# A change to a kernel

A Trainium2 kernel in Tile for eight cores. Each change is traced through the code before it is run; then its result is given, and at the end why.

## The inputs

From the reference program:

~~~python
D_MODEL = 2048
BATCH = 1
SEQ = 256
DEPTH = 2
HEAD_DIM = 128
N_HEADS = D_MODEL // HEAD_DIM
N_SB_HEADS = N_HEADS // 2
N_FOX_HEADS = N_HEADS - N_SB_HEADS
Q_BLOCK = 128
POOL_WINDOWS = (2, 4, 8, 16)
N_POOL_GROUPS = len(POOL_WINDOWS)
POOL_GROUP = D_MODEL // N_POOL_GROUPS
D_FF = ((int(8 * D_MODEL / 3) + 255) // 256) * 256
CONV_WIDTH = 3
N_MOD = 6
EPS = 1e-6
N_ATTN_LAYERS = (DEPTH + 1) // 2
N_POOL_LAYERS = DEPTH // 2
kernel_name = "stickbreak_fox_pool_convffn_adaln"
_drawn_inputs = setup_float32
def setup_float32(seed: int = 0) -> dict:
    key = jax.random.key(0)
    ks = jax.random.split(key, 16)
    n = jax.random.normal
    D, F2 = D_MODEL, 2 * D_FF
    return {
        "x": n(ks[0], (BATCH, SEQ, D), jnp.float32),
        "c": n(ks[1], (BATCH, D), jnp.float32),
        "w_mod": n(ks[2], (DEPTH, D, N_MOD * D), jnp.float32) * (0.5 * D ** -0.5),
        "b_mod": n(ks[3], (DEPTH, N_MOD * D), jnp.float32) * 0.02,
        "norm_gain": 1.0 + 0.1 * n(ks[4], (DEPTH, 2, D), jnp.float32),
        "w_attn_in": n(ks[5], (N_ATTN_LAYERS, D, 3 * D + N_FOX_HEADS), jnp.float32) * D ** -0.5,
        "b_forget": jax.random.uniform(ks[6], (N_ATTN_LAYERS, N_FOX_HEADS), jnp.float32, 1.0, 4.0),
        "w_attn_out": n(ks[7], (N_ATTN_LAYERS, D, D), jnp.float32) * D ** -0.5,
        "w_pool": n(ks[8], (N_POOL_LAYERS, N_POOL_GROUPS, POOL_GROUP, POOL_GROUP), jnp.float32) * POOL_GROUP ** -0.5,
        "pool_scale": 1.0 + 0.1 * n(ks[9], (N_POOL_LAYERS, D), jnp.float32),
        "w_up": n(ks[10], (DEPTH, D, F2), jnp.float32) * D ** -0.5,
        "conv_w": n(ks[11], (DEPTH, CONV_WIDTH, F2), jnp.float32) * CONV_WIDTH ** -0.5,
        "conv_b": n(ks[12], (DEPTH, F2), jnp.float32) * 0.02,
        "w_down": n(ks[13], (DEPTH, D_FF, D), jnp.float32) * D_FF ** -0.5,
        "final_gain": 1.0 + 0.1 * n(ks[14], (D,), jnp.float32),
    }
def setup_float32(seed=0):
    import zlib
    import numpy as np
    out = dict(_drawn_inputs(seed))
    spreads = {}
    factors = {'conv_b': 7.199}
    for name, (base, spread) in spreads.items():
        noise = np.random.default_rng([zlib.crc32(name.encode()), seed]).standard_normal(out[name].shape)
        drawn = base * np.exp(spread * noise) if base else spread * noise
        out[name] = __import__('jax').numpy.asarray(drawn.astype(out[name].dtype))
    for name, factor in factors.items():
        out[name] = (out[name] * factor).astype(out[name].dtype)
    return out
def setup_inputs():
    return {k: jnp.asarray(v).astype(jnp.bfloat16) for k, v in setup_float32(0).items()}
~~~

## The kernel

This version passes the check below.

~~~python
import ml_dtypes
import numpy as np
from concourse import bass, mybir
F32 = mybir.dt.float32
BF = mybir.dt.bfloat16
ACT = mybir.ActivationFunctionType
OP = mybir.AluOpType
AX = mybir.AxisListType
GROUPS = [list(range(8))]
D = 2048
KT = 16
FF = 5632
HID = 704
C0 = 384
C1 = HID - C0
EPS = 1e-6
NEG = -1e30
DEPTH_IN_FLIGHT = 3
WM = 6
UP_ORDER = (0, 1, 2, 5, 3, 4)
def input_shard_spec():
    eight = ("core_a", "core_b", "hbm")
    return {
        "x": (None, None, eight),
        "w_attn_out": (None, None, eight),
        "w_pool": (None, ("core_a", "core_b"), None, "hbm"),
        "w_down": (None, eight, None),
    }
def _tables():
    i = np.arange(128)
    bf = ml_dtypes.bfloat16
    common = np.zeros((128, 3, 128), np.float32)
    common[:, 0] = np.eye(128)
    common[:, 1] = np.where(i[:, None] >= i[None, :], NEG, 0.0)
    common[:, 2] = np.where(i[None, :] > i[:, None], NEG, 0.0)
    upper = np.where(i[:, None] >= i[None, :], -1.0, 0.0).astype(np.float32)
    band = np.zeros((8, 128, 3, 128), np.float32)
    per = np.zeros((8, 128, 8 + 256 + 128), np.float32)
    sel = np.zeros((8, 8, 256), np.float32)
    t = np.arange(256)
    for r in range(8):
        w = (2, 4, 8, 16)[r // 2]
        lag = i[None, :] - i[:, None]
        inside = ((lag >= 0) & (lag < w)).astype(np.float32)
        band[r, :, 0] = inside - np.diag(np.minimum(i + 1, w))
        band[r, :, 1] = inside - w * np.eye(128)
        band[r, :, 2] = ((lag + 128 >= 0) & (lag + 128 < w)).astype(np.float32)
        stick = 1.0 if r < 4 else 0.0
        per[r, :, 0] = 1.0 - stick
        per[r, :, 1] = 0.0 if r < 4 else NEG
        per[r, :, 2 + r // 2] = 1.0
        per[r, :, 8:264] = 1.0 / np.minimum(t + 1, w)
        per[r, :, 264:] = upper
        for h in range(2):
            sel[r, 2 * (r % 4) + h, h * 128 : h * 128 + 128] = 1.0
    return common.astype(bf), per, band.astype(bf), sel
def kernel(tc, ins, outs):
    nc = tc.nc
    out = outs[0]
    with (
        tc.sbuf_pool(name="cst", bufs=1) as cst,
        tc.sbuf_pool(name="wts", bufs=1) as wts,
        tc.sbuf_pool(name="tmp", bufs=2) as tmp,
        tc.psum_pool(name="psm", bufs=2) as psm,
        tc.manual_schedule(engines={mybir.EngineType.PE, mybir.EngineType.Activation, mybir.EngineType.DVE, mybir.EngineType.Pool}),
    ):
        common_np, fl_np, band_np, sel_np = _tables()
        t_common = nc.inline_tensor(common_np, "t_common")
        t_fl = nc.inline_tensor(fl_np, "t_fl")
        t_band = nc.inline_tensor(band_np, "t_band")
        t_sel = nc.inline_tensor(sel_np, "t_sel")
        nc.scalar.preload_act_table_set("natural_log_exp_and_others")
        pid = nc.sync.partition_id()
        pid_a = nc.scalar.partition_id()
        pid_g = nc.gpsimd.partition_id()
        pid_t = nc.tensor.partition_id()
        spare = ["ms"]
        def ps(tag, dt=F32, whole=False):
            tag = "ms" if whole and tag == "dn" else {"dn": "ms", "ms": spare[0]}.get(tag, tag)
            bufs = 4
            return psm.tile([128, 512 if dt == F32 else 1024], dt, tag=tag, bufs=bufs, name=f"ps_{tag}")
        bulk = []
        def load(dst, src, behind=None):
            ins_ = nc.sync.dma_start(out=dst, in_=src)
            if behind is not None:
                tc.add_manual_dep(
                    ins_.ins,
                    behind.ins.name,
                    mybir.DependencyInfo(mybir.DependencyClass.Sync, mybir.DependencyReason.SCHED_ONLY),
                    reason="let the exchange go first",
                )
            bulk.append(ins_)
            if len(bulk) > DEPTH_IN_FLIGHT:
                tc.add_manual_dep(
                    ins_.ins,
                    bulk[-1 - DEPTH_IN_FLIGHT].ins.name,
                    mybir.DependencyInfo(mybir.DependencyClass.Sync, mybir.DependencyReason.SCHED_ONLY),
                    reason="pace",
                )
            return ins_
        w_mod = [ins["w_mod"][l].rearrange("(k p) c -> p k c", p=128) for l in range(2)]
        def load_mod(l, j, behind=None):
            parts = []
            for q in range(2):
                w = wts.tile([128, 8, 256], BF, tag="wm", bufs=WM, name="wm")[:]
                load(w, w_mod[l][:, q * 8 : q * 8 + 8, bass.ds(pid * 256 + j * D, 256)], behind)
                parts.append(w)
            return parts
        x_tok = cst.tile([128, 2, 256], BF, name="x_tok")
        nc.scalar.dma_start(out=x_tok[:], in_=ins["x"][0].rearrange("(b p) c -> p b c", p=128))
        common = cst.tile([128, 3, 128], BF, name="common")
        nc.scalar.dma_start(out=common[:], in_=t_common[:])
        c_rows = cst.tile([16, 128], BF, name="c_rows")
        nc.scalar.dma_start(out=c_rows[:], in_=ins["c"][0, :].rearrange("(k p) -> k p", p=128))
        vec_rows = cst.tile([16, 256], BF, name="vec_rows")
        late_rows = cst.tile([2, 256], BF, name="late_rows")
        own_a = pid_a * 256
        nc.scalar.dma_start(
            out=vec_rows[0:12, :], in_=ins["b_mod"].rearrange("l (j c) -> (l j) c", c=D)[:, bass.ds(own_a, 256)]
        )
        nc.scalar.dma_start(
            out=vec_rows[12:16, :], in_=ins["norm_gain"].rearrange("l n c -> (l n) c")[:, bass.ds(own_a, 256)]
        )
        ident = common[:, 0, :]
        mask_s = common[:, 1, :]
        mask_f = common[:, 2, :]
        wm01 = load_mod(0, 1)
        wm00 = load_mod(0, 0)
        mean_w = cst.tile([128, 1], BF, name="mean_w")
        nc.vector.memset(mean_w[:], 1.0 / D)
        ones8 = cst.tile([8, 128], F32, name="ones8")
        nc.vector.memset(ones8[:], 1.0)
        neg_ones = cst.tile([128, 128], F32, name="neg_ones")
        nc.vector.memset(neg_ones[:], -1.0)
        eps_t = cst.tile([128, 1], F32, name="eps_t")
        nc.vector.memset(eps_t[:], EPS)
        one_t = cst.tile([128, 1], F32, name="one_t")
        nc.vector.memset(one_t[:], 1.0)
        class Block:
            def __init__(self, bufs, cut=1):
                n = len(bufs) * cut
                self.cm = tc.collective(replica_groups=GROUPS, shared_outs=[b[:] for b in bufs], sems=n)
                self.cc = self.cm.__enter__()
                size = 8 * 264 // cut
                self.bufs = bufs if cut == 1 else [b[:, i * size : i * size + size] for b in bufs for i in range(cut)]
                self.n = 0
            def send(self, dst, src, **pattern):
                recv = self.cc.sems[self.n]
                self.n += 1
                inc = self.cc.remote_dma_broadcast_einops(dst, src, remote_sem=recv, **pattern)
                self.cc.wait_inc(recv, inc, acquire=[dst])
                return dst
            def gather(self, src, width):
                flat = self.bufs[self.n][:, 0 : 8 * width]
                words = flat.bitcast(F32).rearrange("p (r f) -> p r f", r=8)
                self.send(words, src.bitcast(F32), repeat="R p f -> S p R f")
                return flat.rearrange("p (r f) -> p r f", r=8)
            def alltoall(self, src, width=256):
                g = self.bufs[self.n][:, 0 : 8 * width].rearrange("p (r f) -> p r f", r=8)
                return self.send(g, src, rearrange="R p S f -> S p R f")
            def close(self):
                assert self.n == len(self.bufs)
                self.cm.__exit__(None, None, None)
        def gx(n):
            return [tmp.tile([128, 8 * 264], BF, tag="gx", bufs=8, name=f"gx{i}") for i in range(n)]
        ss_all = cst.tile([128, 8, 2], F32, name="ss_all")
        blk = Block([ss_all, *gx(2)])
        ss = cst.tile([128, 2], F32, name="ss")
        for b in range(2):
            sq0 = tmp.tile([128, 256], F32, tag="ws", name="sq0", bufs=1)
            nc.scalar.activation(sq0[:], x_tok[:, b, :], ACT.Square, scale=float(D) ** -0.5, accum_out=ss[:, b : b + 1])
        blk.send(ss_all[:], ss[:], repeat="R p t -> S p R t")
        with tc.issue_after(blk.cc.last_trigger.ins):
            nc.gpsimd.dma_start(out=late_rows[0:1, :], in_=ins["pool_scale"][:, bass.ds(pid_g * 256, 256)])
            nc.gpsimd.dma_start(out=late_rows[1:2, :], in_=ins["pool_scale"][:, bass.ds(pid_g * 256, 256)])
            final_row = cst.tile([128, 256], BF, name="final_row")
            nc.gpsimd.dma_start(
                out=final_row[:],
                in_=ins["final_gain"][bass.ds(pid_g * 256, 256)].rearrange("(o c) -> o c", o=1).to_broadcast([128, 256]),
            )
            fl = cst.tile([128, 392], F32, name="fl")
            nc.gpsimd.dma_start(out=fl[:], in_=t_fl[bass.ds(pid_g, 1)].rearrange("a p f -> (a p) f"))
            sel = cst.tile([8, 256], F32, name="sel")
            nc.gpsimd.dma_start(out=sel[:], in_=t_sel[bass.ds(pid_g, 1)].rearrange("a p f -> (a p) f"))
            bfor = cst.tile([8, 1], BF, name="bfor")
            nc.gpsimd.dma_start(out=bfor[:], in_=ins["b_forget"][0, :].rearrange("(h o) -> h o", o=1))
            wf = cst.tile([128, KT, 8], BF, name="wf")
            nc.gpsimd.dma_start(
                out=wf[:], in_=ins["w_attn_in"][0][:, 3 * D : 3 * D + 8].rearrange("(k p) c -> p k c", p=128)
            )
            cv_rows = wts.tile([8, 2, HID], BF, tag="wmix", name="cv_rows")
            for src, row, n in ((ins["conv_w"].rearrange("l t c -> (l t) c"), 0, 6), (ins["conv_b"], 6, 2)):
                nc.gpsimd.dma_start(
                    out=cv_rows[row : row + n], in_=src.rearrange("a (s c) -> a s c", s=2)[:, :, bass.ds(pid_g * HID, HID)]
                )
            band = cst.tile([128, 3, 128], BF, name="band")
            nc.gpsimd.dma_start(out=band[:], in_=t_band[bass.ds(pid_g, 1)].rearrange("a p b f -> (a p) b f"))
            wd0 = wts.tile([128, 6 * D], BF, tag="wd0", bufs=1, name="wdn")
            nc.gpsimd.memset(wd0[64:128, 5 * D :], 0.0)
        not_stick = fl[:, 0:1]
        stick_bias = fl[:, 1:2]
        inv_count = fl[:, 8:264]
        upper = fl[:, 264:392]
        x = cst.tile([128, 2, 256], F32, name="x")
        px = ps("ms", BF)
        for b in range(2):
            for k in range(2):
                nc.tensor.transpose(
                    px[:, k * 256 + b * 128 : k * 256 + b * 128 + 128], x_tok[:, b, k * 128 : k * 128 + 128], ident
                )
        nc.vector.tensor_copy(x[:], px[:, 0:512].rearrange("p (k t) -> p k t", k=2))
        pv = ps("ms", BF)
        nc.tensor.transpose(pv[:, 36:52], c_rows[:], ident[0:16, 0:16])
        cvec = cst.tile([128, 16], F32, name="cvec")
        nc.vector.tensor_copy(cvec[:], pv[:, 36:52])
        cond = cst.tile([128, 16], BF, name="cond")
        ce = tmp.tile([128, 16], F32, name="ce", bufs=1)
        nc.scalar.activation(ce[:], cvec[:], ACT.Exp, scale=-1.0)
        nc.vector.tensor_scalar(ce[:], ce[:], 1.0, None, OP.add)
        nc.vector.reciprocal(ce[:], ce[:])
        nc.vector.tensor_tensor(cond[:], cvec[:], ce[:], OP.mult)
        def columns(rows, n, name):
            pv2 = ps("ms", BF)
            for k in range(2):
                nc.tensor.transpose(pv2[:, k * n : k * n + n], rows[:, k * 128 : k * 128 + 128], ident[0:n, 0:n])
            v = cst.tile([128, 2, n], F32, name=name)
            nc.vector.tensor_copy(v[:], pv2[:, 0 : 2 * n].rearrange("p (k v) -> p k v", k=2))
            return v
        def do_mod(l, j, parts):
            pm = ps("ms")
            for mt in range(2):
                for k in range(KT):
                    nc.tensor.matmul(
                        pm[:, mt : mt + 1],
                        parts[k // 8][:, k % 8, mt * 128 : mt * 128 + 128],
                        cond[:, k : k + 1],
                        start=(k == 0),
                        stop=(k == KT - 1),
                    )
            if not vec_box:
                vec_box.append(columns(vec_rows, 16, "vec"))
            vec = vec_box[0]
            res = cst.tile([128, 2], F32, name=f"mod{l}{j}")
            nc.vector.tensor_tensor(res[:], pm[:, 0:2], vec[:, :, l * 6 + j], OP.add)
            return res
        def mod(l, j):
            return do_mod(l, j, load_mod(l, j))
        def gain_of(l, n, sc):
            vec = vec_box[0]
            res = cst.tile([128, 2], F32, name=f"gain{l}{n}")
            nc.vector.scalar_tensor_tensor(res[:], sc[:], 1.0, vec[:, :, 12 + l * 2 + n], OP.add, OP.mult)
            return res
        def minus(v, name):
            res = cst.tile([128, 2], F32, name=name)
            nc.vector.tensor_scalar(res[:], v[:], -1.0, None, OP.mult)
            return res
        def half_of(t, hf):
            return t[:, :, hf * 128 : hf * 128 + 128]
        big = wts.tile([128, 6 * D], BF, tag="shared", bufs=1, name="wqkv")
        wqkv = big[:].rearrange("p (j k c) -> p j k c", j=3, k=KT)
        w_in = ins["w_attn_in"][0].rearrange("(k p) c -> p k c", p=128)
        def load_qkv(j, behind=None):
            for q in range(2):
                load(
                    wqkv[:, j, q * 8 : q * 8 + 8, :],
                    w_in[:, q * 8 : q * 8 + 8, bass.ds(pid * 256 + j * D, 256)],
                    behind,
                )
        load_qkv(0)
        vec_box = []
        gain = gain_of(0, 0, do_mod(0, 1, wm01))
        ssum = cst.tile([128, 2], F32, name="ssum0")
        nc.vector.tensor_reduce(ssum[:], ss_all[:].rearrange("p r t -> p t r"), axis=AX.X, op=OP.add)
        diag0 = tmp.tile([128, 2, 128], F32, tag="ws", name="diag0", bufs=1)
        for b in range(2):
            nc.vector.tensor_scalar(diag0[:, b, :], ident, ssum[:, b : b + 1], None, OP.mult)
        p2 = ps("ms")
        nc.tensor.matmul(p2[:, 0:256], neg_ones[:], diag0[:].rearrange("p b t -> p (b t)"), start=True, stop=True)
        rstd = cst.tile([128, 256], F32, name="rstd")
        nc.scalar.activation(rstd[:], p2[:, 0:256], ACT.Ln, bias=eps_t[:], scale=-1.0)
        nc.scalar.activation(rstd[:], rstd[:], ACT.Exp, scale=-0.5)
        sh = do_mod(0, 0, wm00)
        hh = {}
        for hf in range(2):
            tok = slice(hf * 128, hf * 128 + 128)
            xn = tmp.tile([128, 2, 128], F32, tag="part", name="xn")
            nc.vector.tensor_tensor(
                xn[:], half_of(x, hf), rstd[:, tok].unsqueeze(1).to_broadcast([128, 2, 128]), OP.mult
            )
            h = tmp.tile([128, 2, 128], BF, tag="sq", name="h")
            for k in range(2):
                last = nc.vector.tensor_scalar(
                    h[:, k, :], xn[:, k, :], gain[:, k : k + 1], sh[:, k : k + 1], OP.mult, OP.add
                )
            g = blk.gather(h[:].rearrange("p k t -> p (k t)"), 256)
            hh[hf] = g.rearrange("p r (k t) -> p (r k) t", k=2)
        blk.close()
        load_qkv(1, last)
        load_qkv(2)
        wm02 = load_mod(0, 2)
        wm04 = load_mod(0, 4)
        k_sb = cst.tile([128, 2, 256], BF, name="k_sb")
        v_sb = cst.tile([128, 2, 256], BF, name="v_sb")
        neg_f = cst.tile([8, 256], F32, name="neg_f")
        bfor32 = cst.tile([8, 1], F32, name="bfor32")
        nc.vector.tensor_copy(bfor32[:], bfor[:])
        ident32 = cst.tile([128, 128], F32, name="ident32")
        nc.vector.tensor_copy(ident32[:], ident)
        cv_mix = cst.tile([8, 128], BF, name="cv_mix")
        for s in range(2):
            nc.vector.tensor_copy(cv_mix[:, s * 64 : s * 64 + 64], cv_rows[:, s, 640:704])
        def softplus(dst, z, shape):
            a = tmp.tile(shape, F32, tag="spa", name=f"spa{shape[0]}", bufs=1)
            nc.scalar.activation(a[:], z, ACT.Abs)
            nc.scalar.activation(a[:], a[:], ACT.Exp, scale=-1.0)
            nc.scalar.activation(a[:], a[:], ACT.Ln, bias=one_t[0 : shape[0], :])
            nc.vector.scalar_tensor_tensor(dst, z, 0.0, a[:], OP.max, OP.add)
        blk = Block(gx(4))
        oo = {}
        def values(hf):
            h = hh[hf]
            pvv = ps("up")
            for k in range(KT):
                nc.tensor.matmul(
                    pvv[:, 0:256], h[:, k, :], wqkv[:, 2, k, :], start=(k == 0), stop=(k == KT - 1)
                )
            nc.vector.tensor_copy(v_sb[:, hf, :], pvv[:, 0:256])
        def attention(hf):
            h = hh[hf]
            nk = hf + 1
            n = 2 * nk * 128
            nkk = nk * 128
            q_sb = tmp.tile([128, 2, 128], BF, name="q_sb")
            def project(j):
                pq = ps("up")
                for hd in range(2):
                    for k in range(KT):
                        nc.tensor.matmul(
                            pq[:, hd * 128 : hd * 128 + 128],
                            wqkv[:, j, k, hd * 128 : hd * 128 + 128],
                            h[:, k, :],
                            start=(k == 0),
                            stop=(k == KT - 1),
                        )
                return pq[:, 0:256].rearrange("p (h t) -> p h t", h=2)
            nc.scalar.activation(q_sb[:], project(0), ACT.Copy, scale=128.0**-0.5)
            yield
            pf = ps("ms")
            for k in range(KT):
                nc.tensor.matmul(pf[0:8, 0:128], wf[:, k, :], h[:, k, :], start=(k == 0), stop=(k == KT - 1))
            zn = tmp.tile([8, 128], F32, tag="y0", name="zn")
            nc.vector.tensor_scalar(zn[:], pf[0:8, 0:128], bfor32[:], -1.0, OP.add, OP.mult)
            spf = tmp.tile([8, 128], F32, tag="y1", name="spf")
            softplus(spf[:], zn[:], [8, 128])
            nc.vector.tensor_tensor_scan(
                neg_f[:, hf * 128 : hf * 128 + 128],
                ones8[:],
                spf[:],
                0.0 if hf == 0 else neg_f[:, 127:128],
                OP.mult,
                OP.add,
            )
            yield
            nc.vector.tensor_copy(half_of(k_sb, hf), project(1))
            yield
            def scores(p, sp4):
                for hd in range(2):
                    for kb in range(nk):
                        dst = p[:, (hd * nk + kb) * 128 : (hd * nk + kb) * 128 + 128]
                        nc.tensor.matmul(
                            dst,
                            k_sb[:, hd, kb * 128 : kb * 128 + 128],
                            q_sb[:, hd, :],
                            start=True,
                            stop=(sp4 is None and kb < hf),
                        )
                        if kb == hf:
                            nc.tensor.matmul(dst, ident, mask_s, start=False, stop=(sp4 is None))
                        if sp4 is not None:
                            if kb + 1 < nk:
                                nc.tensor.matmul(dst, neg_ones[:], sp4[:, hd, kb + 1, :], start=False, stop=False)
                            nc.tensor.matmul(dst, upper[:], sp4[:, hd, kb, :], start=False, stop=True)
            zs = ps("ms")
            scores(zs, None)
            lg = ps("ms")
            for hd in range(2):
                dst = lg[:, hd * nkk : hd * nkk + nkk]
                nc.tensor.matmul(dst, q_sb[:, hd, :], k_sb[:, hd, 0:nkk], start=True, stop=False)
                nc.tensor.matmul(dst, sel[:, hd * 128 : hd * 128 + 128], neg_f[:, 0:nkk], start=False, stop=False)
                nc.tensor.matmul(dst[:, hf * 128 : hf * 128 + 128], ident, mask_f, start=False, stop=True)
            sp = tmp.tile([128, n], F32, tag="part", name=f"sp{hf}")
            softplus(sp[:], zs[:, 0:n], [128, n])
            mx = tmp.tile([128, 2], F32, name="mx")
            nc.vector.tensor_reduce(mx[:], lg[:, 0:n].rearrange("p (h k) -> p h k", h=2), axis=AX.X, op=OP.max)
            nc.vector.tensor_scalar(mx[:], mx[:], -1.0, None, OP.mult)
            pe = tmp.tile([128, n], F32, tag="part", name=f"pe{hf}")
            sm = tmp.tile([128, 2], F32, name="sm")
            for hd in range(2):
                nc.scalar.activation(
                    pe[:, hd * nkk : hd * nkk + nkk],
                    lg[:, hd * nkk : hd * nkk + nkk],
                    ACT.Exp,
                    bias=mx[:, hd : hd + 1],
                    accum_out=sm[:, hd : hd + 1],
                )
            nc.vector.reciprocal(sm[:], sm[:])
            nc.vector.tensor_scalar(sm[:], sm[:], not_stick, None, OP.mult)
            pn = tmp.tile([128, n], BF, tag="pn", name=f"pn{hf}", bufs=1)
            for hd in range(2):
                nc.vector.tensor_scalar(
                    pn[:, hd * nkk : hd * nkk + nkk], pe[:, hd * nkk : hd * nkk + nkk], sm[:, hd : hd + 1], None, OP.mult
                )
            yield
            zr = ps("ms")
            scores(zr, sp[:].rearrange("p (h b t) -> p h b t", h=2, b=nk))
            ws = tmp.tile([128, n], BF, tag="ws", name=f"ws{hf}", bufs=1)
            nc.scalar.activation(ws[:], zr[:, 0:n], ACT.Exp, bias=stick_bias)
            yield
            pt = ps("ms", BF)
            for i in range(2 * nk):
                nc.tensor.transpose(pt[:, i * 128 : i * 128 + 128], pn[:, i * 128 : i * 128 + 128], ident)
            wfx = tmp.tile([128, n], BF, tag="wfx", name=f"wfx{hf}", bufs=1)
            nc.vector.tensor_copy(wfx[:], pt[:, 0:n])
            yield
            po = ps("up")
            for hd in range(2):
                dst = po[:, hd * 128 : hd * 128 + 128]
                mm = [(w, kb) for w in (ws, wfx) for kb in range(nk)]
                for i, (w, kb) in enumerate(mm):
                    nc.tensor.matmul(
                        dst,
                        v_sb[:, kb, hd * 128 : hd * 128 + 128],
                        w[:, (hd * nk + kb) * 128 : (hd * nk + kb) * 128 + 128],
                        start=(i == 0),
                        stop=(i == len(mm) - 1),
                    )
            o = tmp.tile([128, 256], BF, tag="sq", name="o")
            nc.vector.tensor_copy(o[:], po[:, 0:256])
            oo[hf] = blk.gather(o[:], 256).rearrange("p r (k t) -> p (r k) t", k=2)
        def step(gen, n=1):
            for _ in range(n):
                next(gen, None)
        wm03 = load_mod(0, 3)
        wo = wts.tile([128, KT, 256], BF, tag="wo", name="wo")
        w_out = ins["w_attn_out"][0].rearrange("(k p) c -> p k c", p=128)
        for q in range(2):
            load(wo[:, q * 8 : q * 8 + 8, :], w_out[:, q * 8 : q * 8 + 8, :])
        def tap(l, t, mt):
            c = mt * 8 + (l * 3 + t if t < 3 else 6 + l)
            return cvv[:, c : c + 1]
        def residual(hf, p, g):
            for k in range(2):
                xv = x[:, k, hf * 128 : hf * 128 + 128]
                nc.vector.scalar_tensor_tensor(xv, p[:, k * 128 : k * 128 + 128], g[:, k : k + 1], xv, OP.mult, OP.add)
        def squares(hf, aside=False):
            sq = tmp.tile([128, 2, 128], BF, name="sq")
            if aside:
                nc.gpsimd.tensor_tensor(sq[:], half_of(x, hf), half_of(x, hf), OP.mult)
            else:
                nc.scalar.activation(sq[:], half_of(x, hf), ACT.Square)
            return sq
        def mean_square(sq):
            p1 = ps("ms")
            for k in range(2):
                nc.tensor.matmul(p1[:, 0:1], sq[:, k, :], mean_w[:], start=(k == 0), stop=(k == 1))
            return p1[:, 0:1]
        halo = {}
        sent = []
        def send_norm(hf, gain, width, front=None, aside=False):
            w = 2 * width + 2
            sq = squares(hf, aside)
            pay = tmp.tile([128, 264], BF, name="payload", bufs=3)
            for k in range(2):
                nc.vector.tensor_scalar(
                    pay[:, k * width + width - 128 : k * width + width],
                    x[:, k, hf * 128 : hf * 128 + 128],
                    gain[:, k : k + 1],
                    None,
                    OP.mult,
                )
            if front is not None:
                v = pay[:, 0:260].rearrange("p (k t) -> p k t", k=2)
                nc.vector.tensor_copy(v[:, :, 0:2], front)
                halo[hf] = v[:, :, 128:130]
            yield
            sent.append(nc.vector.tensor_copy(pay[:, 2 * width : w].bitcast(F32), mean_square(sq)))
            yield blk.gather(pay[:, 0:w], w), w
        def sum_squares(g, w, n=1):
            g32 = g.rearrange("p r f -> p (r f)").bitcast(F32).rearrange("p (r f) -> p r f", r=8)
            s = tmp.tile([128, 1], F32, name="ssum")
            nc.vector.tensor_reduce(s[:], g32[:, :, w // 2 - n : w // 2], axis=AX.XY, op=OP.add)
            return s
        rs = {}
        def send_ffn(hf, gain, nsh, aside=False):
            front = halo[0] if hf else nsh[:].unsqueeze(2).to_broadcast([128, 2, 2])
            yield from send_norm(hf, gain, 130, front, aside)
        def recv_ffn(l, hf, sent, dest, shared=(3, 6)):
            g, w = sent
            if hf == 0:
                rs[l] = tmp.tile([128, 258], F32, name="rs", bufs=1)
                nc.vector.memset(rs[l][:, 0:2], 1.0)
            s = sum_squares(g, w)
            diag = tmp.tile([128, 128], F32, name="diag", bufs=1)
            nc.vector.tensor_scalar(diag[:], ident, s[:], None, OP.mult)
            yield
            p = ps("ms")
            nc.tensor.matmul(p[:, 0:128], neg_ones[:], diag[:], start=True, stop=True)
            r = rs[l][:, 2 + hf * 128 : 130 + hf * 128]
            nc.scalar.activation(r, p[:, 0:128], ACT.Ln, bias=eps_t[:], scale=-1.0)
            nc.scalar.activation(r, r, ACT.Exp, scale=-0.5)
            lo = 2 if hf == 0 else 0
            scale = rs[l][:, hf * 128 + lo : hf * 128 + 130].unsqueeze(1).to_broadcast([128, 2, 130 - lo])
            for r in range(8):
                v = g[:, r, 0:260].rearrange("p (k t) -> p k t", k=2)[:, :, lo:130]
                (nc.gpsimd if r in shared else nc.vector).tensor_tensor(v, v, scale, OP.mult)
            dest[hf] = lambda k: g[:, k // 2, (k % 2) * 130 : (k % 2) * 130 + 130]
            yield
        def load_up(l, c, split=8, behind=None):
            w = ins["w_up"][l].rearrange("(k p) c -> p k c", p=128)
            lo, n = ((0, C0), (C0, C1))[c]
            ts = []
            for b in range(2):
                t = wts.tile([128, 16 * n], BF, tag=f"wup{c}", bufs=2, name="wup")
                t = t[:].rearrange("p (k s c) -> p k s c", k=8, s=2)
                ts.append(t)
            jobs = [(b, q, s) for b in range(2) for q in range(2) for s in range(2)]
            def run(some, behind):
                for b, q, s in some:
                    k = b * 8 + q * 4
                    load(
                        ts[b][:, q * 4 : q * 4 + 4, s, :],
                        w[:, k : k + 4, bass.ds(pid * HID + s * FF + lo, n)],
                        behind,
                    )
            run(jobs[:split], behind)
            return ts, lambda behind: run(jobs[split:], behind)
        def mix_up(chunks, other):
            mix = wts.tile([128, KT, 128], BF, tag="wmix", bufs=1, name="wmix")
            chunks.append(mix)
            for b in range(2):
                for s in range(2):
                    (other if b == 1 and s == 1 else nc.gpsimd).tensor_copy(
                        mix[:, b * 8 : b * 8 + 8, s * 64 : s * 64 + 64], chunks[1][b][:, :, s, 256:320]
                    )
                yield
        def load_down(l, t, groups=range(4), behind=None):
            v = t[:].rearrange("p (k c) -> p k c", k=6)
            src = ins["w_down"][l]
            for g in groups:
                c = slice(g * 512, g * 512 + 512)
                load(v[:, 0:5, c], src[0:640, c].rearrange("(k p) c -> p k c", p=128), behind)
                if g == 0:
                    load(v[0:64, 5, :], src[640:704, :])
            return v
        cbias = cst.tile([128, 2, 11], F32, name="cbias")
        def up_proj(hf, h, w, cv, act):
            def mm(dst, lhs, ks):
                for k in ks:
                    nc.tensor.matmul(dst, lhs(k), h(k), start=(k == 0), stop=(k == KT - 1))
            def cols(s, mt):
                c, lo = (0, mt * 128) if mt < 3 else (1, mt * 128 - C0)
                return lambda k: w[c][k // 8][:, k % 8, s, lo : lo + 128]
            class Conv:
                def __init__(self, lhs, mt, name):
                    self.lhs, self.mt, self.name = lhs, mt, name
                    self.p = None
                def start(self):
                    self.p = ps("up")
                    mm(self.p[:, 0:130], self.lhs, range(8))
                def newest(self):
                    if self.p is None:
                        self.start()
                    p = self.p
                    mm(p[:, 0:130], self.lhs, range(8, KT))
                    self.y = tmp.tile([128, 128], F32, name=self.name)
                    mt = self.mt
                    bias = cbias[:, cv, mt : mt + 1]
                    if hf == 0:
                        nc.vector.scalar_tensor_tensor(
                            bias, p[:, 0:1], nws[:, cv, mt : mt + 1], tap(cv, 3, mt), OP.mult, OP.add
                        )
                    nc.scalar.activation(self.y[:], p[:, 2:130], ACT.Identity, bias=bias, scale=tap(cv, 2, mt))
                def older(self, t):
                    y = self.y[:]
                    nc.vector.scalar_tensor_tensor(
                        y, self.p[:, t : t + 128], tap(cv, t, self.mt), y, OP.mult, OP.add
                    )
            class Unit:
                def __init__(self, mt):
                    self.mt, self.n = mt, 128
                    if mt == 5:
                        self.n = 64
                        self.convs = [Conv(lambda k: w[2][:, k, :], 10, "y0")]
                    else:
                        self.convs = [Conv(cols(1, mt), 5 + mt, "y1"), Conv(cols(0, mt), mt, "y0")]
                def split(self):
                    y = self.convs[0].y
                    if self.mt == 5:
                        yg = tmp.tile([64, 128], F32, name="yg64", bufs=1)
                        nc.vector.tensor_copy(yg[:], y[64:128, :])
                        y = yg
                    self.yg = y[:]
                def exp_ln(self):
                    self.e = tmp.tile([128, 128], F32, name="sig")[0 : self.n, :]
                    nc.scalar.activation(self.e, self.yg, ACT.Exp, scale=-1.0)
                    nc.scalar.activation(self.e, self.e, ACT.Ln, bias=one_t[0 : self.n, :])
                def sigmoid(self):
                    nc.scalar.activation(self.e, self.e, ACT.Exp, scale=-1.0)
                def times(self):
                    self.ya = self.convs[-1].y[0 : self.n, :]
                    nc.vector.tensor_tensor(self.ya, self.ya, self.yg, OP.mult)
                def store(self):
                    nc.vector.tensor_tensor(act[0 : self.n, self.mt, :], self.ya, self.e, OP.mult)
            order = UP_ORDER
            units = [Unit(mt) for mt in order]
            steps = [(u, s) for u in units for s in range(len(u.convs))]
            dve_fill = [[] for _ in range(len(steps) + 3)]
            act_fill = [[] for _ in range(len(steps) + 3)]
            first = 0
            for u in units[:-1]:
                j = first + len(u.convs) - 1
                act_fill[first + 1].append(u.exp_ln)
                act_fill[first + 2].append(u.sigmoid)
                dve_fill[j + 1].append(u.times)
                dve_fill[first + 3].append(u.store)
                first = j + 1
            final = units[-1]
            before = None
            mixing = mix_up(w, (nc.gpsimd, nc.vector)[cv]) if hf == 0 else None
            for i, (u, s) in enumerate(steps):
                if hf == 0 and i in ((0, 1), (2, 6))[cv]:
                    next(mixing)
                cv_now = u.convs[s]
                if hf == 0 and cv == 1 and i == 6:
                    for ua, sa in steps[6:9]:
                        ua.convs[sa].start()
                cv_now.newest()
                if u is final:
                    yield
                if before is not None:
                    ub, sb = before
                    ub.convs[sb].older(0)
                    if sb == 0:
                        ub.split()
                for f in dve_fill[i]:
                    f()
                cv_now.older(1)
                for f in act_fill[i]:
                    f()
                before = (u, s)
                if u is final and s == 0:
                    for f in dve_fill[i + 1]:
                        f()
                    dve_fill[i + 1] = []
                    cv_now.older(0)
                    u.split()
                    before = None
                if u is final and s == 1:
                    u.exp_ln()
                    u.sigmoid()
                    cv_now.older(0)
                    u.times()
                    u.store()
                yield
        evac = []
        def down_proj(hf, act, w, lead=6, cut=False):
            spare[0] = "up"
            part = tmp.tile([128, KT, 128], BF, tag="part", name="part")
            order = UP_ORDER
            sizes = (3, 3, 2, 3, 3, 2) if cut else (3, 3, 3, 3, 2, 2)
            groups = list(zip(("dn",) * 4 + ("up",) * 2, sizes))
            halves = []
            def mm(p, i, m, ks):
                if cut:
                    m = m % 8 * 2 + m // 8
                for k in ks:
                    nc.tensor.matmul(
                        p[:, i * 128 : i * 128 + 128],
                        w[:, k, m * 128 : m * 128 + 128],
                        act[:, k, :],
                        start=(k == order[0]),
                        stop=(k == order[-1]),
                    )
            opened = []
            m = 0
            for tag, n in groups:
                opened.append((ps(tag, whole=True), m, n))
                m += n
            for p, m, n in opened[:lead]:
                mm(p, 0, m, order[:-1])
            yield
            for g, (p, m, n) in enumerate(opened):
                mm(p, 0, m, order[-1:] if g < lead else order)
                for i in range(1, n):
                    mm(p, i, m + i, order)
                view = part[:, m : m + n, :].rearrange("p m t -> p (m t)")
                if g == 5:
                    evac.append(nc.scalar.copy(view, p[:, 0:256]))
                elif g % 2 == 0:
                    nc.scalar.copy(view, p[:, 0 : n * 128])
                else:
                    nc.vector.tensor_copy(view, p[:, 0 : n * 128])
                if cut and g in (2, 5):
                    halves.append(blk.alltoall(part[:, m + n - 8 : m + n, :], 128))
                if g < 5:
                    yield
            yield halves if cut else blk.alltoall(part[:].rearrange("p (s k) t -> p s (k t)", k=2))
        def reduce_own(rcv):
            p = ps("ms")
            for r in range(8):
                nc.tensor.matmul(p[:, 0:256], ident, rcv[:, r, :], start=(r == 0), stop=(r == 7))
            return p
        def weave(main, side):
            result = None
            for i, got in enumerate(main):
                result = got
                for gen in side.get(i, ()):
                    next(gen, None)
            return result
        def once(fn):
            fn()
            yield
        def up_act(hf, h, wup, cv, side):
            spare[0] = "ms"
            act = tmp.tile([128, 6, 128], BF, name="act")
            nc.gpsimd.memset(act[64:128, 5, :], 0.0)
            weave(up_proj(hf, h, wup, cv, act), side)
            return act
        def attn_out(hf):
            p = ps("dn")
            for mt in range(2):
                for k in range(KT):
                    nc.tensor.matmul(
                        p[:, mt * 128 : mt * 128 + 128],
                        wo[:, k, mt * 128 : mt * 128 + 128],
                        oo[hf][:, k, :],
                        start=(k == 0),
                        stop=(k == KT - 1),
                    )
            residual(hf, p, g1)
        wup0 = [load_up(0, 0)[0], load_up(0, 1)[0]]
        wdn0 = load_down(0, wd0)
        qa, qb = attention(0), attention(1)
        for gen in (qa, qb, qa, qa, qb, qa):
            step(gen)
        values(0)
        step(qa)
        step(qb)
        step(qa, 2)
        late = columns(late_rows, 2, "late")
        pc = ps("ms", BF)
        for mt in range(11):
            row = cv_rows[:, mt // 5, mt % 5 * 128 : mt % 5 * 128 + 128] if mt < 10 else cv_mix[:]
            nc.tensor.transpose(pc[:, mt * 8 : mt * 8 + 8], row, ident[0:8, 0:8])
        cvv = cst.tile([128, 88], F32, name="cvv")
        nc.vector.tensor_copy(cvv[:], pc[:, 0:88])
        cv3 = cvv[:].rearrange("p (m v) -> p m v", v=8)
        nws = cst.tile([128, 2, 11], F32, name="nws")
        for l in range(2):
            nc.vector.scalar_tensor_tensor(
                nws[:, l, :], cv3[:, :, l * 3], -1.0, cv3[:, :, l * 3 + 1], OP.mult, OP.subtract
            )
            nc.vector.tensor_tensor(nws[:, l, :], nws[:, l, :], cv3[:, :, l * 3 + 2], OP.subtract)
        step(qb)
        g1 = do_mod(0, 2, wm02)
        h0 = {}
        hh0, hh1 = {}, {}
        attn_out(0)
        gain2 = gain_of(0, 1, do_mod(0, 4, wm04))
        nsh2 = minus(do_mod(0, 3, wm03), "nsh2")
        f0a = send_ffn(0, gain2, nsh2)
        next(f0a)
        h0[0] = next(f0a)
        step(qb, 2)
        first = recv_ffn(0, 0, h0[0], hh0)
        step(first)
        values(1)
        step(qb)
        step(first)
        def second_half():
            attn_out(1)
            f0b = send_ffn(1, gain2, nsh2)
            next(f0b)
            yield
            h0[1] = next(f0b)
            blk.close()
            yield
            yield from recv_ffn(0, 1, h0[1], hh0, range(8))
        wm05 = load_mod(0, 5)
        wm11 = load_mod(1, 1)
        wm12 = load_mod(1, 2)
        wpc = wts.tile([128, 4, 256], BF, name="wpc")
        load(wpc[:], ins["w_pool"][0, 0].rearrange("(k p) c -> p k c", p=128))
        p_tok = cst.tile([128, 2, 256], BF, name="p_tok")
        h1 = {}
        rcv = {}
        mods = {}
        def between(hf):
            residual(hf, reduce_own(rcv[hf]), mods["g2"])
            parcel = send_norm(hf, mods["gainp"], 128, None, hf == 0)
            next(parcel)
            yield
            g, w = next(parcel)
            yield
            s = sum_squares(g, w)
            nc.scalar.activation(s[:], s[:], ACT.Ln, bias=eps_t[:])
            nc.scalar.activation(s[:], s[:], ACT.Exp, scale=-0.5)
            yield
            p = ps("ms")
            pair = pid_t & 6
            for k in range(4):
                nc.tensor.matmul(
                    p[:, 0:256],
                    g[:, bass.ds(pair + k // 2, 1), (k % 2) * 128 : (k % 2) * 128 + 128].rearrange("p o f -> p (o f)"),
                    wpc[:, k, :],
                    start=(k == 0),
                    stop=(k == 3),
                )
            nc.scalar.activation(p_tok[:, hf, :], p[:, 0:256], ACT.Copy, scale=s[:])
            yield
            pd = ps("ms")
            for k in range(2):
                dst = pd[:, k * 128 : k * 128 + 128]
                ch = slice(k * 128, k * 128 + 128)
                if hf == 1:
                    nc.tensor.matmul(dst, p_tok[:, 0, ch], band[:, 2, :], start=True, stop=False)
                nc.tensor.matmul(dst, p_tok[:, hf, ch], band[:, hf, :], start=(hf == 0), stop=True)
            d = tmp.tile([128, 256], F32, tag="ws", name="d", bufs=1)
            nc.vector.tensor_tensor(
                d[:].rearrange("p (k t) -> p k t", k=2),
                pd[:, 0:256].rearrange("p (k t) -> p k t", k=2),
                inv_count[:, hf * 128 : hf * 128 + 128].unsqueeze(1).to_broadcast([128, 2, 128]),
                OP.mult,
            )
            residual(hf, d, mods["gp"])
            parcel = send_ffn(hf, mods["gain3"], mods["nsh3"], True)
            next(parcel)
            yield
            h1[hf] = next(parcel)
            yield
        parts = {}
        def mod05():
            mods["g2"] = do_mod(0, 5, wm05)
            parts["14"] = load_mod(1, 4)
        def mod11():
            mods["gainp"] = gain_of(1, 0, do_mod(1, 1, wm11))
        def mod12():
            mods["gp"] = cst.tile([128, 2], F32, name="gp")
            nc.vector.tensor_tensor(mods["gp"][:], do_mod(1, 2, wm12)[:], late[:, :, 0], OP.mult)
        def mod14():
            mods["gain3"] = gain_of(1, 1, do_mod(1, 4, parts["14"]))
        def mod13():
            mods["nsh3"] = minus(do_mod(1, 3, parts["13"]), "nsh3")
        def mod15():
            g4 = do_mod(1, 5, parts["15"])
            mods["diag4"] = cst.tile([128, 2, 128], BF, name="diag4")
            for k in range(2):
                nc.vector.tensor_scalar(mods["diag4"][:, k, :], ident, g4[:, k : k + 1], None, OP.mult)
        wup1 = []
        rest_up = []
        def up1_first():
            ts, rest = load_up(1, 0, 6)
            wup1.append(ts)
            rest_up.append(rest)
        second = second_half()
        wd1 = wts.tile([128, 6 * D], BF, tag="shared", bufs=1, name="wdn")
        def clear():
            nc.gpsimd.memset(wd1[64:128, 5 * D :], 0.0)
        act = up_act(0, hh0[0], wup0, 0, {0: [once(clear)], 1: [second], 3: [second]})
        blk = Block(gx(6))
        rcv[0] = weave(down_proj(0, act, wdn0, 2), {1: [second], 2: [second, once(mod05)], 4: [once(mod11)]})
        parts["13"] = load_mod(1, 3, evac[-1])
        ga = between(0)
        act = up_act(
            1,
            hh0[1],
            wup0,
            0,
            {
                0: [once(mod12)],
                2: [ga],
                3: [once(mod14), ga, once(lambda: load_down(1, wd1, range(1), sent[-1]))],
                5: [once(mod13), once(up1_first), ga],
                6: [ga],
                7: [ga],
                9: [ga],
            },
        )
        rest_up[0](sent[-1])
        wup1.append(load_up(1, 1)[0])
        first = recv_ffn(1, 0, h1[0], hh1)
        rcv[1] = weave(down_proj(1, act, wdn0), {3: [first], 4: [first]})
        gb = between(1)
        def last_loads():
            parts["wdn1"] = load_down(1, wd1, range(1, 4), sent[-1])
            parts["15"] = load_mod(1, 5)
        blk_bufs = []
        def last_block():
            nonlocal blk
            blk.close()
            blk_bufs.extend(gx(4))
            blk = Block(blk_bufs, 2)
        act = up_act(0, hh1[0], wup1, 1, {2: [gb], 4: [gb, once(last_loads)], 6: [gb], 7: [gb], 8: [gb], 11: [gb]})
        wdn1 = parts["wdn1"]
        def finish(hf):
            both = blk_bufs[2 * hf + 1]
            banks = []
            for k in range(2):
                banks.append(ps("ms"))
                nc.tensor.matmul(
                    banks[k][:, 0:128], x[:, k, hf * 128 : hf * 128 + 128], ident32[:], start=True, stop=False
                )
            for k in range(2):
                for r in range(8):
                    nc.tensor.matmul(
                        banks[k][:, 0:128], rcv[hf][k][:, r, :], mods["diag4"][:, k, :], start=False, stop=(r == 7)
                    )
                pay = tmp.tile([128, 264], BF, name="payload", bufs=3)
                sq = tmp.tile([128, 128], F32, tag="sq", name="sqf")
                nc.scalar.activation(
                    sq[:],
                    banks[k][:, 0:128],
                    ACT.Square,
                    scale=float(D) ** -0.5,
                    accum_out=pay[:, 128:130].bitcast(F32),
                )
                ch = slice(k * 128, k * 128 + 128)
                nc.vector.tensor_tensor(pay[:, 0:128], banks[k][:, 0:128], final_row[:, ch], OP.mult)
                blk.gather(pay[:, 0:130], 130)
            yield
            s = tmp.tile([128, 1], F32, name="ssum")
            nc.vector.tensor_reduce(
                s[:].unsqueeze(2),
                both[:].bitcast(F32).rearrange("p (k w) -> p k w", k=2)[:, :, 0:520]
                .rearrange("p k (r f) -> p k r f", r=8)[:, :, :, 64],
                axis=AX.XY,
                op=OP.add,
            )
            g = both[:].rearrange("p (k w) -> p k w", k=2)[:, :, 0:1040].rearrange("p k (r f) -> p r k f", r=8)
            nc.scalar.activation(s[:], s[:], ACT.Ln, bias=eps_t[:])
            nc.scalar.activation(s[:], s[:], ACT.Exp, scale=-0.5)
            res = tmp.tile([128, 8, 256], BF, tag="part", name="res")
            def write(lo, hi, engine):
                rows = out[0, hf * 128 : hf * 128 + 128, lo * 256 : hi * 256]
                engine.dma_start(out=rows, in_=res[:, lo:hi, :].rearrange("p r f -> p (r f)"))
            split = res[:].rearrange("p r (k f) -> p r k f", k=2)
            nc.scalar.activation(split[:, 6:8], g[:, 6:8, :, 0:128], ACT.Copy, scale=s[:])
            write(6, 8, nc.scalar)
            for lo in (0, 2, 4):
                nc.vector.tensor_scalar(split[:, lo : lo + 2], g[:, lo : lo + 2, :, 0:128], s[:], None, OP.mult)
                write(lo, lo + 2, nc.sync)
            yield
        def second_recv():
            last_block()
            yield
            yield from recv_ffn(1, 1, h1[1], hh1)
        second = second_recv()
        rcv[0] = weave(down_proj(0, act, wdn1, cut=True), {0: [second], 3: [second], 4: [second]})
        fa = finish(0)
        act = up_act(1, hh1[1], wup1, 1, {3: [once(mod15)], 4: [fa]})
        rcv[1] = weave(down_proj(1, act, wdn1, cut=True), {0: [fa]})
        fb = finish(1)
        step(fb, 2)
        blk.close()
~~~

## The check

Each version is built for the chip and then run in the instruction-level simulator with its race detector on. The run must end, and the outputs must be finite and agree with the reference within bounds. A version can fail by a data race, a semaphore race, a deadlock, NaN or inf, wrong values, a read of memory that it has not written, or a refusal by the build. The simulator fills memory that was never written with NaN and refuses most reads of bytes that still belong to an earlier tile. Tile gives a tile its slot at its first write; tiles of one tag take their slots in the order in which the code first writes them, while other ready work may be reordered; a deadlock over slots is found when the kernel is built.

## Change 1, to the kernel above

~~~diff
--- before.py
+++ after.py
@@ -17,7 +17,7 @@
 NEG = -1e30
 DEPTH_IN_FLIGHT = 3
 WM = 6
-UP_ORDER = (0, 1, 2, 5, 3, 4)
+UP_ORDER = (0, 1, 2, 3, 5, 4)
 def input_shard_spec():
     eight = ("core_a", "core_b", "hbm")
     return {
~~~

### Trace

1. The diff has one hunk: `UP_ORDER` goes from `(0, 1, 2, 5, 3, 4)` to `(0, 1, 2, 3, 5, 4)`. It feeds `order = UP_ORDER` in `up_proj` (units, `steps`, the fill lists, tags y0, y1, sig, yg64, "up" PSUM banks, `act`) and in `down_proj` (contraction order over `act[:, k, :]` and `w[:, k, ...]`).

2. `steps` by hand. Unit 5 has one conv, the others two. Before: 0:(0,0) 1:(0,1) 2:(1,0) 3:(1,1) 4:(2,0) 5:(2,1) 6:(5,0) 7:(3,0) 8:(3,1) 9:(4,0) 10:(4,1). After: 0 to 5 unchanged, 6:(3,0) 7:(3,1) 8:(5,0) 9:(4,0) 10:(4,1). There are 11 steps in both, and the last unit is still 4.

3. Do the early starts overrun the "up" banks? At `i == 6` with `hf == 0 and cv == 1`, `steps[6:9]` starts three convs, now 3.0, 3.1 and 5.0. Step 5's bank is still held until its `older(0)`, and 3 + 1 = 4 = `bufs`. Step 9 takes step 5's slot, whose last read is issued at step 6. Each tile is a whole 2 KiB bank, so the open groups do not share one; the Trainium skill's page "PSUM — Partial Sum Buffer" makes `first_mm` clear bits per bank × quadrant, so none disturbs another. This closes.

4. Is `w[2]` present when unit 5 reads it? `next(mixing)` runs at steps `((0, 1), (2, 6))[cv]`. The first call appends the tile and fills k 0..7; the second fills k 8..15. The start at step 6 needs k 0..7, and `newest` at step 8 needs the rest, written from step 6. Moving unit 5 later only loosens this.

5. Tag rotation with two slots. y0: unit 5 (step 8) reuses unit 2's slot, whose store sits in `dve_fill[4 + 3]`, step 7. Unit 4 (step 10) reuses unit 3's, whose store is in `dve_fill[9]`. y1: unit 4 (step 9) reuses unit 2's, last used by `times` at step 6. sig: unit 5 (step 9) reuses unit 2's, free after step 7; unit 4 (step 10) reuses unit 3's, free after step 9. No cycle appears.

6. Are all fill entries drained? For each `u in units[:-1]` the code places `times` in `dve_fill[j + 1]` and `store` in `dve_fill[first + 3]`.
   - Unit 0: first 0, j 1, store in 3.
   - Unit 2: first 4, j 5, store in 7.
   - Unit 3, after: first 6, j 7, `exp_ln` in `act_fill[7]`, `sigmoid` in 8, `times` in 8, store in 9.
   - Unit 5, after: first 8, j 8, `exp_ln` in 9, `sigmoid` in 10, `times` in 9, store in 11.

   Before the change, unit 5 had first 6 and store in 9, and unit 3 had first 7 and store in 10.

7. Who runs `dve_fill[11]`? The loop runs `for f in dve_fill[i]` with i from 0 to 10. The only look-ahead is `if u is final and s == 0: for f in dve_fill[i + 1]`, at i = 9, which runs list 10. The list exists, since its length is `len(steps) + 3` = 14, so no index error arises. After the loop nothing walks the remainder. At i = 10, `u.store()` is called for unit 4 alone. Unit 5's `store` is therefore never issued.

8. Does anything else write `act[0:64, 5, :]`? `store` with `self.mt == 5` and `self.n == 64` is its writer. `up_act` writes only the other half: `nc.gpsimd.memset(act[64:128, 5, :], 0.0)`. So partitions 0..63 of block 5 remain unwritten in every `act` tile.

9. Who reads them? `down_proj` runs `mm(p, 0, m, order[:-1])` with `order[:-1]` = (0, 1, 2, 3, 5), and `act[:, k, :]` covers all 128 partitions. In the first call, `down_proj(0, act, wdn0, 2)`, `act` is the first tile of its tag, so no earlier tile wrote those 64 partitions × 128 columns. `w[0:64, 5, ...]` holds real weights, so any NaN there spreads into every output column. No ordering of the queues supplies the missing write.

10. The remaining place is the `start`/`stop` flags in `down_proj`. `order[0]` is 0 and `order[-1]` is 4 in both versions, so each group still opens and closes once.

11. Weighing: slots, banks and accumulation flags hold. The missing store is certain on every schedule and is met at the first `down_proj`. The forecast is a read of never-written memory in `act[0:64, 5, :]`; the same fault could instead be reported as the NaN it carries forward, which is the second choice.

Verdict before the run: it reads memory that it has not written, or goes out of bounds (chance of passing: 2 in 100).

### Result

The version read memory that it had not written, or went out of bounds.

~~~text
concourse.bass_interp.WorkerFailure: Worker process crashed during simulation: 1 (exit code 1), 2 (exit code 1), 3 (exit code 1), 4 (exit code 1), 5 (exit code 1), 6 (exit code 1), 7 (exit code 1), 8 (exit code 1)
Worker 1 raised RuntimeError: Attempt to read data for sbuf tensor act_919 (id: 120) accessed memory that's partially uninitialized
(The other workers' errors are in this exception's `raised`, and on stderr.)
~~~

## Trying a fix

Step 7 of the trace already found this fault: tile `act_919`, `partially uninitialized` in Worker 1's error, lacks unit 5's `store`, left in `dve_fill[11]`. The repair must issue it after unit 5's `sigmoid` from `act_fill[10]`; the branch for the final unit's second conv does.

~~~diff
--- before.py
+++ after.py
@@ -657,4 +657,6 @@
                     before = None
                 if u is final and s == 1:
+                    for f in dve_fill[i + 1]:
+                        f()
                     u.exp_ln()
                     u.sigmoid()
~~~

At i = 10 the new loop walks list 11, which holds only unit 5's `store`; its `times` ran at step 9 and its `sigmoid` just before. All six blocks of `act` are then written. Unit 5's y0 and sig slots are held until step 10, but unit 4 takes unit 3's slots, free after step 9, and the next call starts later. No new tile or bank is added, so the remaining risk is a second hidden fault. Chance of passing: 94 in 100.

The patched version passed the check.

The run confirms that walking `dve_fill[i + 1]` at the final unit's second conv gives `act[0:64, 5, :]` its writer and that the outputs agree with the reference; it does not test other orders, and the patched version was not run on a chip. The patch cures the fault and keeps the new `UP_ORDER`; it gives up no part of the change. By the code, the same walk could stand after the loop over `steps`; that form was not run.

## Why change 1 failed

The rule comes from the code: a deferred closure acts only if its list is walked. In the passing kernel unit 5's store was in list 9, and unit 3's, in list 10, was caught by the look-ahead under `u is final and s == 0`. A chip would be harmed too (not run): the matmul would take leftover SBUF bytes in place of 64 channels on each core.

The trace in hindsight. Step 7 decided it, and it holds, as do the recounts in steps 6, 8 and 9. The result settles the doubt left in step 11 between a refused read and a NaN carried forward: the simulator refused the read. The closures in steps 3 to 5 agree with the code, and the patched version, which keeps the new order, passed with them. No second fault showed.

To carry over. When a change reorders units whose work is deferred into per-step lists, recompute the list index of each deferred call and check that the loop, or its tail code, walks that list, above all for a short unit moved next to the end.
